# A change to a kernel

A Trainium2 kernel in Tile. Each change is traced through the code before it is run; then its result is given, and at the end why.

## The inputs

From the reference program:

~~~python
D_MODEL = 1024
BATCH = 1
SEQ = 256
DEPTH = 2
GRID_W = 64
CTX_LEN = 256
NA_HEAD_DIM = 64
NA_HEADS = D_MODEL // NA_HEAD_DIM
NA_WIDTH = NA_HEADS * NA_HEAD_DIM
NA_ROWS = 8
NA_COLS = 16
NA_QBLOCK = 128
SSM_HEAD_DIM = 64
SSM_INNER = D_MODEL
SSM_HEADS = SSM_INNER // SSM_HEAD_DIM
SSM_GROUPS = 4
SSM_STATE = 128
SSM_CONV = 5
SSM_CHUNK = 128
SSM_CONV_DIM = SSM_INNER + 2 * SSM_GROUPS * SSM_STATE
EVEN_IN = 3 * NA_WIDTH + SSM_INNER + SSM_CONV_DIM + 2 * SSM_HEADS
EVEN_MIX = NA_WIDTH + SSM_INNER
SC_WIDTH = D_MODEL
SC_CONV = 3
FFN_DIM = 256 * ((8 * D_MODEL // 3 + 255) // 256)
N_EXPERTS = 8
TOP_K = 2
EXPERT_DIM = 7 * D_MODEL // 2
MOE_BLOCK = 128
N_EVEN = (DEPTH + 1) // 2
N_ODD = DEPTH // 2
DEEPNORM_ALPHA = (2 * DEPTH) ** 0.25
DEEPNORM_BETA = (8 * DEPTH) ** -0.25
LN_EPS = 1e-5
RMS_EPS = 1e-5
kernel_name = 'hybrid_natten_ssd_shortconv_moe'
~~~

The reference program's inputs, by name, type and shape:

~~~text
x: float32 [1, 256, 1024]
c: float32 [1, 1024]
ctx: float32 [1, 256, 1024]
c_ctx: float32 [1024]
ada_w: float32 [2, 1024, 6144]
ada_b: float32 [2, 6144]
ln_g: float32 [2, 2, 1024]
ln_b: float32 [2, 2, 1024]
even_w_in: float32 [1, 1024, 6176]
na_rpb: float32 [1, 16, 15, 31]
ssm_conv_w: float32 [1, 5, 2048]
ssm_conv_b: float32 [1, 2048]
ssm_dt_bias: float32 [1, 2, 16]
ssm_a_log: float32 [1, 2, 16]
ssm_d: float32 [1, 16]
ssm_norm_w: float32 [1, 1024]
even_w_out: float32 [1, 2048, 1024]
ffn_w1: float32 [1, 1024, 2816]
ffn_w3: float32 [1, 1024, 2816]
ffn_w2: float32 [1, 2816, 1024]
sc_w_in: float32 [1, 1024, 3072]
sc_conv_w: float32 [1, 3, 1024]
sc_w_out: float32 [1, 1024, 1024]
moe_router: float32 [1, 1024, 8]
moe_w1: float32 [1, 8, 1024, 3584]
moe_w3: float32 [1, 8, 1024, 3584]
moe_w2: float32 [1, 8, 3584, 1024]
~~~

## The kernel

This version passes the check below. Parts that the changes do not touch are left out, as marked.

~~~python
from itertools import islice
import concourse.bass as bass
import concourse.tile as tile
from concourse import mybir
from concourse.masks import make_identity
F32 = mybir.dt.float32
F32R = mybir.dt.float32r
I32 = mybir.dt.int32
U32 = mybir.dt.uint32
AF = mybir.ActivationFunctionType
OP = mybir.AluOpType
AX = mybir.AxisListType
PSUM = bass.MemoryType.PSUM
DRAM = bass.MemoryType.DRAM
P = 128
D = 1024
KT = D // P
T = 256
NTT = T // P
GW = 64
ROWS = T // GW
HD = 64
HEADS = 16
NKR, NKC = 8, 16
GROUPS, HG = 4, 4
CHUNK = 128
FFN = 2816
NF = FFN // P
NE = 8
ED = 3584
NEF = ED // P
CAP = 128
ALPHA = 4 ** 0.25
EPS = 1e-5
NEG = -1e30
SPAN = 5 * 31 + GW
RAW = 2048
NRAW, MORE = 3, 6
NHI, NLO, MOREHI = 4, 4, 2
LATE = 4
EARLY = 4
RATE = 2
REST = 3
ONACT = ((0, 1), (1, 1))
LEFT = 4
X32 = 2
WIDE2 = 1
CHUNKS = ((0, 1024), (1024, 1024), (2048, 1024), (3072, 512))
class Kernel:
    def __init__(self, tc, io, out):
        self.tc, self.nc, self.io, self.out = tc, tc.nc, io, out
        self.pools = {}
    def pool(self, name, bufs=1, **kw):
        if "space" not in kw:
            kw.setdefault("side", "left")
            kw["reuse_waits"] = "tile"
        p = self.pools[name] = self.tc.tile_pool(name=name, bufs=bufs, **kw)
        return p.__enter__()
    def close(self, *names):
        for n in names:
            self.pools.pop(n).__exit__(None, None, None)
    def pad(self, pool, n):
        self.nc.vector.memset(pool.tile([P, n // 4], F32, name=f"pad{n}", bufs=1)[:, 0:1], 0.0)
    def acc(self, name="acc"):
        return self.ps.tile([P, 512], F32, name=name, tag="acc", bufs=4)
    def tmp(self, name="tmp"):
        return self.ps.tile([P, 512], F32, name=name, tag="tmp", bufs=3)
    def split(self, hi, lo, src, eng=None, heng=None):
        nc = self.nc
        if heng is None:
            self.high = nc.scalar.copy(hi, src)
        else:
            heng.tensor_copy(hi, src)
        return (eng or nc.vector).tensor_tensor(lo, src, hi.bitcast(F32), op=OP.subtract)
    def mm3(self, out, ah, al, bh, bl, start, stop):
        mm = self.nc.tensor.matmul
        mm(out, ah, bh, start=start, stop=False)
        mm(out, ah, bl, start=False, stop=False)
        mm(out, al, bh, start=False, stop=stop)
    def background(self, tasks, every):
        self.tasks, self.every, self.loads = tasks, every, 0
    def step(self):
        while self.tasks:
            if next(self.tasks[0], None) is not None:
                return
            self.tasks.pop(0)
    def drain(self):
        self.inside = True
        while self.tasks:
            self.step()
        self.inside = False
    def raw_tile(self):
        pool = next(self.special, None)
        if pool is None:
            pool = self.raws[self.nraw % len(self.raws)]
            self.nraw += 1
        return pool.tile([P, RAW], F32, name="wraw")
    def raw(self, src, kk, cols):
        r = self.raw_tile()
        if not self.inside:
            self.loads += 1
            if self.loads % self.every == 0:
                self.inside = True
                self.step()
                self.inside = False
        v = r[:, :kk * cols].rearrange("p (k c) -> p k c", k=kk)
        self.nc.sync.dma_start(v, src)
        return v
    def behind(self, later, ins):
        self.tc.add_manual_dep(later.ins, ins.ins.name, mybir.DependencyInfo(
            mybir.DependencyClass.NoSync, mybir.DependencyReason.DATA), reason="order")
    def pinned(self, ins):
        return self.tc.keep_in_program_order(ins)
    def granule(self, v):
        n, c = v.shape[1], v.shape[2]
        h = self.his[self.ngran % len(self.his)].tile([P, 1024], F32R, name="whi")
        l = self.wlo.tile([P, 1024], F32R, name="wlo")
        h, l = [t[:, :n * c].rearrange("p (k c) -> p k c", k=n) for t in (h, l)]
        self.ngran += 1
        low = self.split(h, l, v)
        if self.high_fence:
            self.behind(self.high, self.high_fence)
        if self.fences:
            self.behind(low, self.fences.pop(0))
        return h, l
    def by_feature(self, w, c0, cols, first=None):
        ahead = list(first or ())
        for c in range(c0, c0 + cols, 256):
            v = ahead.pop(0) if ahead else self.raw(w[:, :, c:c + 256], KT, 256)
            for f in range(2):
                yield self.granule(v[:, :, f * P:(f + 1) * P])
    def by_k(self, w, kk, cols, last=0):
        g = 1024 // cols
        ks = list(range(0, kk - last, RAW // cols)) + list(range(kk - last, kk + 1))
        for k0, k1 in zip(ks, ks[1:]):
            m = k1 - k0
            v = self.raw(w[:, k0:k0 + m, :], m, cols)
            for k in range(0, m, g):
                h, l = self.granule(v[:, k:k + g, :])
                for i in range(g):
                    yield k0 + k + i, h[:, i, :], l[:, i, :]
    def kpn(self, w):
        return w.rearrange("(k p) n -> p k n", p=P)
    def constants(self):
# ... lines 145 to 148 left out
        self.ident = c.tile([P, P], F32, name="ident")
        make_identity(nc, self.ident)
        self.ones = self.work.tile([P, P], F32, name="ones", bufs=1)
        nc.vector.memset(self.ones, 1.0)
        self.eps = c.tile([P, 1], F32, name="eps")
        nc.vector.memset(self.eps, EPS)
        self.ada_memory(self.work, 512)
        self.ada_bank = lambda: self.ps.tile([P, 512], F32, name="pa", tag="ada", bufs=1)
        crow = self.work.tile([16, P], F32, name="crow", bufs=1)
# ... lines 158 to 161 left out
        self.csil = c.tile([P, KT, 32], F32, name="csil")
        nc.vector.memset(self.csil, 0.0)
        nc.scalar.activation(self.csil[:, :, 0:2], pt[:, 0:16].rearrange("p (r k) -> p k r", r=2), AF.Silu)
        self.modT = [c.tile([P, 2, 48], F32, name=f"modT{i}") for i in range(2)]
    def vector_rows(self):
# ... lines 167 to 176 left out
        for s in self.vec_sets:
            rows = self.tok.tile([P, P], F32, name="vrows", bufs=2)
# ... lines 179 to 183 left out
    def vectors(self):
        nc, c = self.nc, self.const
        self.vecT = {}
        for i, (s, rows) in enumerate(zip(self.vec_sets, self.vec_rows)):
# ... lines 188 to 190 left out
            t = c.tile([P, n], F32, name=f"vecT{i}")
# ... lines 192 to 196 left out
    def ada(self, layer, m0, n, gates=(), cols=True, pin=False):
        nc, io = self.nc, self.io
        c0, c = m0 * D, n * D // 4
# ... lines 200 to 226 left out
        if gates:
            flat = self.dram.tile([4, c], F32, name=f"gates{layer}{m0}")
# ... lines 229 to 232 left out
    def steps(self, task, n):
        self.inside = True
        for _ in range(n):
            next(task)
        self.inside = False
    def ada_memory(self, pool, c):
        self.ada_bias = pool.tile([P, c], F32, name="ada_bias", bufs=1)
        self.nc.gpsimd.memset(self.ada_bias, 0.0)
        self.ada_rows = pool.tile([P, c], F32, name="ada_rows", bufs=1)
    def first_bias(self):
        self.fbias = self.tok.tile([P, 4, P], F32, name="fbias", bufs=1)
        self.nc.gpsimd.memset(self.fbias, 0.0)
        bv = self.io["ada_b"][0:1, 0:2048].rearrange("a (m q j c) -> (a m) j q c", m=2, q=4, j=2)
        for m in range(2):
            for r in range(2):
                self.nc.scalar.dma_start(self.fbias[64 * m + r:64 * m + r + 33:32], bv[m])
    def first_modulation(self, quarter):
# ... lines 250 to 262 left out
        rows = self.tok.tile([P, P], F32, name="frows", bufs=2)
# ... lines 264 to 268 left out
        mv = self.modT[0][:, :, 0:16].rearrange("p r (m k) -> p r m k", m=2)[:, :, :, h]
# ... lines 270 to 272 left out
    def even_inputs(self, quarter):
        nc = self.nc
        for k in range(2 * quarter, 2 * quarter + 2):
# ... lines 276 to 279 left out
            u = self.work.tile([P, 512], F32, name="u32", bufs=2)
# ... lines 281 to 284 left out
            self.first_high.append(self.high)
    def proj_T(self, out, w, uh, ul, n, ks=range(KT)):
        for k in ks:
            self.mm3(out[:, :n], w[0][:, k], w[1][:, k], uh[:, k, :n], ul[:, k, :n], k == 0, k == KT - 1)
        return out[:, :n]
    def proj_tok(self, w, c0, n):
        accs = [self.acc("pK") for _ in range(n // 2)]
        ks = list(self.by_k(w[:, :, c0:c0 + 256], KT, 256))
        for i in range(n):
            for k, wh, wl in ks:
                s = slice(i * P, (i + 1) * P)
                self.mm3(accs[i // 2][:, (i % 2) * 256:(i % 2 + 1) * 256], self.uh[:, k, s], self.ul[:, k, s], wh, wl,
                         k == 0, k == KT - 1)
        return [a.rearrange("p (i c) -> p i c", i=2) for a in accs]
    def conv_silu(self, p, f, ns, dst):
        nc = self.nc
        ci = self.cvp.tile([P, 2, T + 4], F32, name="ci", bufs=2)
# ... lines 302 to 304 left out
        cv = self.cvp.tile([P, 2, T], F32, name="cv", bufs=2)
# ... lines 306 to 312 left out
    def xbc_start(self, quarter):
        for wt, p in self.xbc_first:
            self.proj_T(p, wt, self.uh, self.ul, 2 * T, range(2 * quarter, 2 * quarter + 2))
    def xbc(self):
        nc = self.nc
        for blk in range(4):
            for f in range(4):
# ... lines 320 to 328 left out
                xs = self.cvp.tile([P, 2, T], F32, name="xs", bufs=2)
# ... lines 330 to 342 left out
    def dts(self):
# ... lines 344 to 346 left out
        wd = sp.tile([P, KT, 32], F32, name="wd")
        nc.gpsimd.dma_start(wd, w[:, :, 6144:6176])
        bias = sp.tile([P, 2], F32, name="dtb")
# ... lines 350 to 359 left out
        d4 = sp.tile([P, 512], F32, name="dt4")
        nc.scalar.copy(d4, p4)
        sel = sp.tile([P, 2, 2, 32], F32, name="dtsel")
# ... lines 363 to 374 left out
        self.other = sp.tile([P, P], F32, name="other")
# ... lines 376 to 380 left out
        x = sp.tile([P, CHUNK], F32, name="dx")
        nc.vector.tensor_scalar(x, p[:, :CHUNK], bias[:, 0:1], None, op0=OP.add)
        self.dtx = sp, x, bias
    def decays(self):
        nc = self.nc
        sp, x, bias = self.dtx
        row = lambda name: sp.tile([P, CHUNK], F32, name=name)
        e, z, s = row("de"), row("dz"), row("ds")
        nc.scalar.activation(e, x, AF.Abs)
        nc.scalar.activation(e, e, AF.Exp, scale=-1.0)
# ... lines 391 to 401 left out
        na = sp.tile([P, 1], F32, name="na")
# ... lines 403 to 409 left out
        self.cumd = self.dram.tile([P, CHUNK], F32, name="cumd")
        nc.gpsimd.dma_start(self.cumd, cum)
        last = sp.tile([P, 2], F32, name="last")
# ... lines 413 to 427 left out
        for j, name in enumerate(("dtc", "cumc", "remc", "farc")):
            t = self.ssd.tile([P, 2, 4, HEADS], F32, name=name)
# ... lines 430 to 437 left out
    def scan_group(self, g):
# ... lines 439 to 441 left out
        for d in range(2):
            t = sp.tile([P, 2, 4, CHUNK], F32, name=f"rb{d}", bufs=2)
# ... lines 444 to 451 left out
        cb = sp.tile([P, 2, T], F32, name="cb", bufs=1)
        nc.scalar.copy(cb, pc.rearrange("p (j i) -> p j i", j=2))
        cbm = sp.tile([P, 2, 2, P], F32, name="cbm", bufs=1)
# ... lines 455 to 458 left out
        for q in range(2):
            xw = sp.tile([P, 2, 4, HD], F32, name="xw", bufs=2)
# ... lines 461 to 467 left out
        S = sp.tile([P, 512], F32, name="S", bufs=1)
        nc.scalar.copy(S, pS)
        py = self.tmp("py")
        for h in range(4):
            col = lambda t, d, q: t[:, d, q, 4 * g + h:4 * g + h + 1]
            E = sp.tile([P, 2, 2, CHUNK], F32, name="E", bufs=2)
# ... lines 474 to 478 left out
            O = sp.tile([P, 2, P], F32, name="O", bufs=2)
            for q in range(2):
                nc.scalar.activation(O[:, q, :], rb[q][:, 1 - q, h, :], AF.Exp, bias=col(self.remc, q, q))
            M = sp.tile([P, 2, 2, P], F32, name="M", bufs=2)
            t = sp.tile([P, 2, P], F32, name="Mt", bufs=2)
# ... lines 484 to 496 left out
        for i in range(2):
# ... lines 498 to 504 left out
            for d in range(2):
                t = sp.tile([P, 4, HD], F32, name="yt", bufs=2)
# ... lines 507 to 510 left out
    def gate_norm(self):
        nc, io, sp = self.nc, self.io, self.scr
        w = self.kpn(io["even_w_in"][0])
        zs = sp.tile([P, 2, D], F32, name="zs")
# ... lines 515 to 517 left out
        ss = sp.tile([P, 2, GROUPS], F32, name="ss")
        for i in range(2):
            for g in range(GROUPS):
                yv = self.y[:, i, g * 256:(g + 1) * 256]
                nc.vector.tensor_mul(yv, yv, zs[:, i, g * 256:(g + 1) * 256])
                sq = sp.tile([P, 256], F32, name="sq", bufs=2)
                nc.scalar.activation(sq, yv, AF.Square, accum_out=ss[:, i, g:g + 1])
        nc.scalar.activation(ss, ss, AF.Sqrt, bias=self.eps, scale=1.0 / 256)
# ... lines 526 to 530 left out
    def turn_state(self, k):
        nc = self.nc
        pt = self.tmp()
        for i in range(2):
            nc.tensor.transpose(pt[:, i * P:(i + 1) * P], self.y[:, i, k * P:(k + 1) * P], self.ident)
        u = self.work.tile([P, 512], F32, name="u32", bufs=2)
        nc.vector.tensor_scalar(u[:, :T], pt[:, :T], self.vecT["norm_w"][:, k:k + 1], None, op0=OP.mult)
        self.split(self.sh[:, k, :], self.sl[:, k, :], u[:, :T])
    def values(self, blk):
        w = self.kpn(self.io["even_w_in"][0])
        c = slice(blk * 256, (blk + 1) * 256)
        for i, p in enumerate(self.proj_tok(w, 2048 + blk * 256, 4)):
            self.nc.scalar.copy(self.vtok[:, 2 * i:2 * i + 2, c], p)
    def attend_in(self, pair, wq, wk):
        nc, at = self.nc, self.att
        q = at.tile([P, T], F32, name="q", bufs=2)
        kk = at.tile([P, 2 * T], F32, name="k", bufs=2)
# ... lines 548 to 552 left out
        bias = at.tile([P, 2, 6, GW], F32, name="bias", bufs=1)
# ... lines 554 to 558 left out
    def bias_rows(self, pair):
        rpb = self.io["na_rpb"]
        rows = self.att.tile([P, 2, 224], F32, name="rows", bufs=2)
        for half in range(2):
            src = bass.AP(tensor=rpb.tensor, offset=rpb.offset + 2 * pair * 465 + (5 - half) * 31 - 48,
                          ap=[[1, GW], [465, 2], [1, SPAN]])
            self.nc.gpsimd.dma_start(rows[half * GW:(half + 1) * GW, :, :SPAN], src)
        return rows
    def attend_scores(self, q, kk, bias):
        nc, at = self.nc, self.att
        es = [None] * 4
        for i in range(2):
# ... lines 571 to 577 left out
            for h, s in enumerate(ss):
                nc.vector.tensor_tensor(s[:, :T], s[:, :T],
                                        bias[:, h, 2 - 2 * i:6 - 2 * i, :].rearrange("p r c -> p (r c)"), op=OP.add)
                m = at.tile([P, 4], F32, name="m", bufs=8)
                nc.vector.tensor_reduce(m[:, 0:1], s, axis=AX.X, op=OP.max, negate=True)
                e = at.tile([P, 512], F32, name="e", bufs=5)
# ... lines 584 to 588 left out
    def attend_out(self, pair, es):
        nc, at = self.nc, self.att
        pT = at.tile([P, 2, 4, T], F32, name="pT", bufs=1)
# ... lines 592 to 598 left out
        po = self.acc("po")
# ... lines 600 to 605 left out
    def attention(self):
        w = self.kpn(self.io["even_w_in"][0])
        wq, wk = self.by_feature(w, 0, D), self.by_feature(w, D, D)
        n = HEADS // 2
        self.rows_ahead = self.bias_rows(0)
        a = self.attend_in(0, wq, wk)
        for p in range(n):
            es = self.attend_scores(*a)
            if p + 1 < n:
                a = self.attend_in(p + 1, wq, wk)
            self.turn_state(p)
            self.attend_out(p, es)
# ... lines 618 to 622 left out
        def part(t, i, h, x):
            ah, al, k, wh, wl = x
            s = slice(i * P, (i + 1) * P)
            self.mm3(accs[i][h], ah[:, k, s], al[:, k, s], wh, wl, t == 0, t == total - 1)
# ... lines 627 to 638 left out
    def out_steps(self, todo, h):
        for ah, al, d, wk, k0, n in todo:
            for k, wh, wl in self.by_k(wk[:, :, h * 512:(h + 1) * 512], n, 512):
                yield ah, al, k + k0 + d, wh, wl
    def rstd(self, st):
        nc = self.nc
        mv = self.small.tile([P, 2], F32, name="mv", bufs=2)
        nc.vector.bn_aggr(mv, st)
        rs = self.small.tile([P, 1], F32, name="rs", bufs=2)
        nc.scalar.activation(rs, mv[:, 1:2], AF.Sqrt, bias=self.eps)
        nc.vector.reciprocal(rs, rs)
        return mv, rs
    def ready(self, func, after):
        t = self.small.tile([P, 1], F32, name="ready", bufs=1)
        self.nc.scalar.activation(t, after, func, bias=self.eps, scale=0.0)
    def residual_norm(self, accs, gate, n, factor):
        nc = self.nc
        sts = [self.small.tile([P, 2, 6], F32, name="st", bufs=2) for _ in range(NTT)]
# ... lines 657 to 663 left out
        for i in range(NTT):
            mv, rs = self.rstd(sts[i])
            nm = self.small.tile([P, 1], F32, name="nm", bufs=2)
# ... lines 667 to 673 left out
    def affine(self, pool, layer, s, nlayer, nsc, nsh):
        nc = self.nc
        li = (layer * 2 + s) * KT
        g, b = self.vecT["ln_g"][:, li:li + KT], self.vecT["ln_b"][:, li:li + KT]
        m = self.modT[nlayer][:, 0, :]
        ab = pool.tile([P, 2, KT], F32, name="ab", bufs=2)
        nc.vector.tensor_scalar_add(ab[:, 0], m[:, nsc * KT:(nsc + 1) * KT], 1.0)
        nc.vector.tensor_mul(ab[:, 1], ab[:, 0], b)
        nc.vector.tensor_add(ab[:, 1], ab[:, 1], m[:, nsh * KT:(nsh + 1) * KT])
        nc.vector.tensor_mul(ab[:, 0], ab[:, 0], g)
        return ab
    def turn(self, n, ab, hi, lo, keep=None):
        nc = self.nc
        for k in range(KT):
# ... lines 688 to 690 left out
            u = keep[:, k, :] if keep is not None else self.work.tile([P, 512], F32, name="u32", bufs=2)[:, :T]
# ... lines 692 to 695 left out
            if hi is not None:
                low = self.split(hi[:, k, :], lo[:, k, :], u)
                if k % 4 == 3:
                    self.fences.append(low)
    def norm_rows(self, layer, s, gb):
        for j, v in enumerate(("ln_g", "ln_b")):
            self.nc.sync.dma_start(gb[:, j, :], self.io[v][layer, s:s + 1, :].rearrange("a d -> (a d)")
                                   .partition_broadcast(P))
        return gb
    def keep_residual(self, n, gb, factor):
        stt = self.nc.vector.scalar_tensor_tensor
        for i in range(NTT):
            for h in range(2):
                c = slice(h * 512, (h + 1) * 512)
                r = self.h[:, i, c]
                self.pinned(stt(r, n[:, i, c], factor, gb[:, 0, c], op0=OP.mult, op1=OP.mult))
                yield
                self.pinned(stt(r, gb[:, 1, c], factor, r, op0=OP.mult, op1=OP.add))
                yield
    def ffn(self, uh, ul, hh, hl, first, later):
        nc, io = self.nc, self.io
        ws = [self.by_feature(self.kpn(io[v][0]), 0, FFN, (t,)) for v, t in zip(("ffn_w1", "ffn_w3"), first)]
        for f in range(NF):
            p = self.acc("pf")
            for j in range(2):
                self.proj_T(p[:, j * T:], next(ws[j]), uh, ul, T)
            s = self.fp.tile([P, T], F32, name="fs", bufs=2)
            nc.scalar.activation(s, p[:, :T], AF.Silu)
            nc.vector.tensor_mul(s, s, p[:, T:])
            self.split(hh[:, f, :], hl[:, f, :], s)
            next(later, None)
    def short_conv(self, uh, ul, mh, ml, first, later):
# ... lines 728 to 730 left out
        for ft in range(KT):
# ... lines 732 to 735 left out
            ci = self.fp.tile([P, T + 2], F32, name="sci", bufs=2)
            nc.gpsimd.memset(ci[:, 0:1], 0.0)
            nc.gpsimd.memset(ci[:, T + 1:T + 2], 0.0)
            gc = self.fp.tile([P, T], F32, name="sgc", bufs=2)
            nc.scalar.copy(gc, reg[0])
            nc.vector.tensor_mul(ci[:, 1:T + 1], gc, reg[1])
            cv = self.fp.tile([P, T], F32, name="scv", bufs=2)
# ... lines 743 to 749 left out
    def front(self):
        nc, io = self.nc, self.io
        two = lambda pool, name, k, n=T: (pool.tile([P, k, n], F32R, name=name + "h"),
                                          pool.tile([P, k, n], F32R, name=name + "l"))
        self.uh, self.ul = two(self.pool("u", side="right"), "u", KT, 2 * T)
        cx = self.tok = self.pool("tok")
        self.h = cx.tile([P, 2, D], F32, name="x0")
        self.hctx = cx.tile([P, 2, D], F32, name="hctx")
        xv = io["x"][0].rearrange("(i p) d -> p i d", p=P)
        self.sc1 = self.work.tile([P, 2, KT], F32, name="sc1", bufs=1)
        early = self.pool("early", EARLY)
        self.raws = [self.wraw] * NRAW + [early] * EARLY
# ... lines 762 to 785 left out
        self.raws = [self.wraw] * NRAW
        self.close("early")
        self.close("tok")
        self.vtok = self.pool("v", side="right").tile([P, 4, D], F32, name="vtok")
        self.y = self.pool("y", side="right").tile([P, 2, D], F32, name="y")
        sp = self.ssd = self.pool("ssd")
        self.xtok = sp.tile([P, 4, D], F32, name="xtok")
        self.BT = sp.tile([P, 4, T], F32, name="BT")
        self.CT = sp.tile([P, 4, T], F32, name="CT")
        self.Btok = sp.tile([P, 2, 512], F32, name="Btok")
        self.dskip = sp.tile([P, HEADS], F32, name="dskip")
        nc.gpsimd.dma_start(self.dskip, io["ssm_d"][0:1, :].rearrange("a h -> (a h)").partition_broadcast(P))
        self.tri = sp.tile([P, 2, P], F32, name="tri")
# ... lines 799 to 814 left out
        gates = gp.tile([P, 2, D], F32, name="gates")
# ... lines 816 to 824 left out
        self.raws = [self.wraw] * NRAW + [more]
        self.ah, self.al = two(self.pool("mixa"), "mixa", KT)
        at = self.att = self.pool("att")
        self.window = at.tile([P, GW], F32, name="window")
# ... lines 829 to 837 left out
        self.raws = [self.wraw] * NRAW
        self.close("att", "more0", "y", "v", "u")
        more = self.pool("more1", 4)
        self.raws = [self.wraw] * NRAW + [more] * 4
        self.special = iter([self.wraw] * 10)
        fp = self.fp = self.pool("f", side="right")
        self.h = fp.tile([P, 2, D], F32, name="h")
        nc.sync.dma_start(self.h, xv)
        n = fp.tile([P, 2, D], F32, name="n")
# ... lines 847 to 857 left out
        gb = self.norm_rows(0, 0, fp.tile([P, 2, D], F32, name="rows", bufs=1))
        hh, hl = two(f2, "fh", NF)
        gate1 = fp.tile([P, D], F32, name="gate2")
# ... lines 861 to 863 left out
        self.raws, self.nraw = [more] * 3 + [self.wraw] * NRAW, 0
# ... lines 865 to 874 left out
        gb = self.norm_rows(0, 1, fp.tile([P, 2, D], F32, name="rows", bufs=1))
# ... lines 876 to 880 left out
        self.last = self.pool("last")
        self.n = self.in_last()
        self.wide = self.pool("wide", MORE)
        self.raws, self.nraw = [self.wide] * MORE + [self.wraw] * NRAW, 0
# ... lines 885 to 894 left out
    def route_constants(self):
        nc, lp = self.nc, self.late
        self.pad(lp, 96)
        self.slots = lp.tile([P, P], F32, name="slots")
        nc.gpsimd.iota(self.slots, pattern=[[1, P]], base=0, channel_multiplier=0, allow_small_or_imprecise_dtypes=True)
        t = self.fp.tile([P, P], F32, name="before32")
# ... lines 901 to 903 left out
        self.before = lp.tile([P, P], F32R, name="before")
        nc.gpsimd.tensor_copy(self.before, t)
        self.onesr = lp.tile([P, P], F32R, name="onesr")
        nc.gpsimd.tensor_copy(self.onesr, self.ones)
        self.router = self.work.tile([P, 512], F32, name="u32", bufs=2)[:, :KT * 32].rearrange("p (k e) -> p k e", k=KT)
        nc.gpsimd.memset(self.router, 0.0)
        nc.gpsimd.dma_start(self.router[:, :, :NE], self.kpn(self.io["moe_router"][0]))
        self.groups = lp.tile([P, NE], F32, name="groups")
# ... lines 912 to 915 left out
    def in_last(self):
        return self.last.tile([P, RAW], F32, name="wraw").rearrange("p (i d) -> p i d", i=2)
    def route(self):
# ... lines 919 to 931 left out
        l4 = mo.tile([P, 512], F32, name="x32", bufs=X32)[:, :T]
# ... lines 933 to 939 left out
        lg = mo.tile([P, NTT, NE], F32, name="lg")
        self.pad(mo, 64)
        nc.vector.tensor_copy(lg, pl[:, :NTT * NE].rearrange("p (i e) -> p i e", i=NTT))
        top = mo.tile([P, NTT, 8], F32, name="top")
        idx = mo.tile([P, NTT, 8], U32, name="idx")
# ... lines 945 to 947 left out
        idf = mo.tile([P, NTT, 2], F32, name="idf")
        nc.vector.tensor_copy(idf, idx[:, :, 0:2])
        oh = mo.tile([P, NTT * 2, NE], F32, name="oh")
# ... lines 951 to 953 left out
        A = mo.tile([P, NTT, NE], F32R, name="A")
# ... lines 955 to 959 left out
        last = nc.tensor.matmul(pp[:, 8:16], self.before, A[:, 1, :], start=False, stop=True)
        with self.tc.issue_after(last.ins):
            self.steps(self.gate_task, 1)
        self.pos = mo.tile([P, NTT, NE], F32, name="pos")
        nc.vector.tensor_copy(self.pos, pp[:, 0:16].rearrange("p (i e) -> p i e", i=NTT))
        self.A = A.bitcast(F32)
        gw = mo.tile([P, NTT, 2], F32, name="gw")
# ... lines 967 to 971 left out
        go = mo.tile([P, NTT * 2, NE], F32, name="go")
        nc.vector.tensor_tensor(go, oh, gw.rearrange("p i r -> p (i r)").unsqueeze(2).to_broadcast([P, NTT * 2, NE]),
                                op=OP.mult)
        self.G = mo.tile([P, NTT, NE], F32, name="G")
# ... lines 976 to 978 left out
    def overfull(self):
# ... lines 980 to 983 left out
        cnt = mo.tile([P, NE], F32, name="cnt")
        self.pad(mo, 320)
        nc.vector.tensor_copy(cnt, pp[:, 0:8])
        big = mo.tile([P, 8], F32, name="big")
        bix = mo.tile([P, 8], U32, name="bix")
        nc.vector.max(out=big, in_=cnt)
        nc.vector.max_index(out=bix, in_max=big, in_values=cnt)
        ov = mo.tile([P, 8], F32, name="ov")
        nov = mo.tile([P, 1], F32, name="nov")
        nc.vector.tensor_scalar(ov, big, float(CAP), None, op0=OP.is_gt)
        nc.vector.tensor_reduce(nov, ov, axis=AX.X, op=OP.add)
        self.bixi = mo.tile([P, 8], I32, name="bixi")
        nc.vector.tensor_copy(self.bixi, bix)
        self.bixf = mo.tile([P, 8], F32, name="bixf")
        nc.vector.tensor_copy(self.bixf, bix)
        self.novi = mo.tile([P, 1], I32, name="novi")
        nc.vector.tensor_copy(self.novi, nov)
    def bank(self, name="bank"):
        return self.ps.tile([P, 512], F32, name=name, tag="bank", bufs=8)
    def places(self, pos, A):
        pe = self.mo.tile([P, NTT, 2, CAP], F32R, name="pe", bufs=1)
        for j, (p, a) in enumerate(zip(pos, A)):
            for i in range(NTT):
                one = self.nc.vector.tensor_scalar(pe[:, i, j, :], self.slots, p[i], a[i],
                                                   op0=OP.is_equal, op1=OP.mult)
        return pe, one
    def gathered(self, pe, k0, n, ne=2):
        banks = []
        for k in range(k0, k0 + n):
            if k % 2 == 0:
                banks.append(self.bank())
            c = slice(k * P, (k + 1) * P)
            out = banks[-1][:, k % 2 * 256:k % 2 * 256 + ne * CAP]
            for i in range(NTT):
                for j, part in enumerate((self.nh, self.nl)):
                    self.nc.tensor.matmul(out, part[:, i, c], pe[:, i, :ne].rearrange("p e c -> p (e c)"),
                                          start=(i == 0 and j == 0), stop=(i == NTT - 1 and j == 1))
        return banks
    def modulated(self, banks, k0, j, n, x32, quick=False):
        for k in range(n):
            v = banks[k // 2][:, k % 2 * 256 + j * CAP:k % 2 * 256 + (j + 1) * CAP]
            sc, sh = [self.ab[:, t, k0 + k:k0 + k + 1] for t in range(2)]
            if quick and k % 2:
                self.nc.vector.tensor_scalar(x32[:, k, :], v, sc, sh, op0=OP.mult, op1=OP.add)
            else:
                self.nc.scalar.activation(x32[:, k, :], v, AF.Identity, scale=sc, bias=sh)
    def gather(self, e, xs, quick=False):
        col = lambda t: [[t[:, i, e + j:e + j + 1] for i in range(NTT)] for j in range(2)]
        pe, one = self.places(col(self.pos), col(self.A))
        self.pair = pe, col(self.G)
        x32 = lambda n: (self.mo.tile([P, 512], F32, name="x32", bufs=X32)[:, :n * P]
                         .rearrange("p (k c) -> p k c", k=n))
        if quick:
            self.fences = [one]
            held = []
            for k0 in range(0, KT, 2):
                b = self.gathered(pe, k0, 2)
                held.append(b)
                x = x32(2)
                self.modulated(b, k0, 0, 2, x, True)
                self.fences.append(self.split(*[t[:, k0:k0 + 2, :] for t in xs[0]], x))
            yield
            for k0 in range(0, KT, 4):
# ... lines 1047 to 1049 left out
            yield
        else:
            for k0 in range(0, KT, 4):
                b = self.gathered(pe, k0, 4)
# ... lines 1054 to 1058 left out
    def rest(self, pe, G, j):
# ... lines 1060 to 1066 left out
        back = mo.tile([P, T], F32R, name="back", bufs=2)
        nc.vector.tensor_copy(back, pt[:, :T])
        gs = mo.tile([P, 1], F32, name="gs", bufs=2)
        nc.vector.tensor_copy(gs, pt[:, T:T + 1])
        return back, gs
    def weigh(self, po, gs):
        nc, mo = self.nc, self.hid
        parts = []
        for h in range(2):
            c = slice(h * 512, (h + 1) * 512)
            o = self.mo.tile([P, 512], F32, name="x32", bufs=X32)
            nc.vector.scalar_tensor_tensor(o, po[h], gs, self.gate_last[:, c], op0=OP.mult, op1=OP.mult)
            oh = mo.tile([P, 512], F32R, name="hth", bufs=2)
            ol = mo.tile([P, 512], F32R, name="htl", bufs=2)
            self.split(oh, ol, o)
            parts.append((oh, ol))
        return parts
    def combine(self, parts, back):
        nc = self.nc
        for h, (oh, ol) in enumerate(parts):
            c = slice(h * 512, (h + 1) * 512)
            for i in range(NTT):
                pc = self.bank()
                nc.tensor.matmul(pc, back[:, i * P:(i + 1) * P], oh, start=True, stop=False)
                nc.tensor.matmul(pc, back[:, i * P:(i + 1) * P], ol, start=False, stop=True)
                nc.vector.tensor_add(self.h[:, i, c], self.h[:, i, c], pc)
    def rows3(self, banks, ah, al, wh, wl, start, stop):
        mm = self.nc.tensor.matmul
        at = lambda w, b: w[:, b * 512:(b + 1) * 512]
        for b, p in enumerate(banks):
            mm(p, ah, at(wh, b), start=start, stop=False)
            mm(p, al, at(wh, b), start=False, stop=False)
        for b, p in enumerate(banks):
            mm(p, ah, at(wl, b), start=False, stop=stop)
    def up(self, w, c0, n, x, amid=None):
        banks = [self.bank() for _ in range(n // 512)]
        kk = RAW // n
        for k0 in range(0, KT, kk):
            if amid and k0 == KT // 2:
                amid()
            v = self.raw(w[:, k0:k0 + kk, c0:c0 + n], kk, n)
            for k1 in range(0, kk, 1024 // n):
                wh, wl = self.granule(v[:, k1:k1 + 1024 // n])
                for j in range(1024 // n):
                    k = k0 + k1 + j
                    self.rows3(banks, x[0][:, k], x[1][:, k], wh[:, j], wl[:, j], k == 0, k == KT - 1)
        return banks
    def down(self, w, c0, ht, po):
        n = 4 * len(ht)
        for j, wh, wl in self.by_k(w[:, c0 // P:c0 // P + n], n, D):
            th, tl = ht[j // 4]
            k = c0 // P + j
            self.rows3(po, th[:, j % 4], tl[:, j % 4], wh, wl, k == 0, k == NEF - 1)
    def turn_hidden(self, hs, n, two=True):
        nc = self.nc
        out = []
        for j0 in range(0, n // P, 4):
            pt = self.bank()
            for j in range(4):
                nc.tensor.transpose(pt[:, j * P:(j + 1) * P], hs[:, (j0 + j) * P:(j0 + j + 1) * P], self.ident)
            v = pt.rearrange("p (j c) -> p j c", j=4)
            if two:
                t = [self.hid.tile([P, 512], F32R, name=v, bufs=2).rearrange("p (j c) -> p j c", j=4)
                     for v in ("hth", "htl")]
                self.split(t[0], t[1], v)
            else:
                t = self.mo.tile([P, 512], F32, name="x32", bufs=X32).rearrange("p (j c) -> p j c", j=4)
                nc.scalar.copy(t, v)
            out.append(t)
        return out
    def gate_up(self, hs, banks):
        for b, p in enumerate(banks):
            self.nc.scalar.activation(hs[:, b * 512:(b + 1) * 512], p, AF.Silu)
    def hidden(self, hs, banks):
        for b, p in enumerate(banks):
            s = hs[:, b * 512:(b + 1) * 512]
            self.nc.vector.tensor_mul(s, s, p)
    def experts(self):
        nc, io, mo = self.nc, self.io, self.mo
        w1, w3, w2 = [io[v][0] for v in ("moe_w1", "moe_w3", "moe_w2")]
        def fetch(e):
            xs = []
            for _ in range(2):
                x2 = mo.tile([P, 2, KT * CAP], F32R, name="x2", tag="x2", bufs=3)
                xs.append([x2[:, j].rearrange("p (k c) -> p k c", k=KT) for j in range(2)])
            return xs, self.gather(e, xs, e == 0)
        xs, steps = fetch(0)
        next(steps)
        after = None
        for e in range(NE):
            wu = [self.kpn(w[e]) for w in (w1, w3)]
            wd = self.kpn(w2[e])
            po, last, x = None, None, xs[e % 2]
            for c, (c0, n) in enumerate(CHUNKS):
                def turned():
                    nonlocal last
                    last = c0 - n, self.turn_hidden(hs, n)
                first = self.up(wu[0], c0, n, x, turned if c == 1 else None)
                if e == 0 and c == 0:
                    next(steps)
                    back, gs = self.rest(*self.pair, 0)
                    self.overfull()
                    for _ in self.keep_residual(self.n, self.rows, ALPHA):
                        pass
                hs = self.hid.tile([P, 1024], F32, name="hs", bufs=1)
                self.gate_up(hs, first)
                if c == 0 and after:
                    after, parts = None, after()
                second = self.up(wu[1], c0, n, x)
                self.hidden(hs, second)
                if c > 0:
                    po = po or [self.bank(), self.bank()]
                    self.down(wd, *last, po)
                elif e > 0:
                    self.combine(*parts)
                if c > 0:
                    last = c0, self.turn_hidden(hs, n)
                if e % 2 and e + 1 < NE and c in (1, 2):
                    if c == 1:
                        xn, steps = fetch(e + 1)
                    next(steps)
                if c == 2 and e + 1 < NE:
                    nxt = self.rest(*self.pair, (e + 1) % 2)
            def after(wd=wd, last=last, po=po, gs=gs, back=back):
                self.down(wd, *last, po)
                return self.weigh(po, gs), back
            if e + 1 < NE:
                back, gs = nxt
                if e % 2:
                    xs = xn
        parts = after()
        self.combine(*parts)
        self.last_rows = self.in_last()
        nc.vector.tensor_copy(self.last_rows[:, :, 0:1], po[1][:, 0:2].unsqueeze(2))
        self.norm_rows(1, 1, self.last_rows)
        self.raws = self.ring
        self.spill()
    def spill(self):
        nc, io, mo, tc = self.nc, self.io, self.mo, self.tc
        w1, w3, w2 = [io[v][0] for v in ("moe_w1", "moe_w3", "moe_w2")]
        n = nc.values_load(self.novi[0:1, 0:1], min_val=0, max_val=3,
                           skip_runtime_bounds_check_because="512 choices hold at most three counts above 128")
        turn = mo.tile([P, 1], F32, name="turn")
        nc.vector.memset(turn, 0.0)
        with tc.For_i(0, n) as r:
            e = nc.values_load(self.bixi[0:1, bass.ds(r, 1)], min_val=0, max_val=NE - 1,
                               engines=(mybir.EngineType.SP,),
                               skip_runtime_bounds_check_because="an index among eight")
            m = mo.tile([P, 2, NE], F32, name="sm")
            nc.vector.tensor_scalar(m[:, 0], self.slots[:, 0:NE], turn, None, op0=OP.is_equal)
            nc.vector.tensor_mul(m[:, 0], m[:, 0], self.bixf)
            ef = mo.tile([P, 8], F32, name="sef")
            nc.vector.tensor_reduce(ef[:, 0:1], m[:, 0], axis=AX.X, op=OP.add)
            nc.vector.tensor_scalar(m[:, 1], self.slots[:, 0:NE], ef[:, 0:1], None, op0=OP.is_equal)
            nc.vector.tensor_scalar_add(turn, turn, 1.0)
            for i in range(NTT):
                for j, v in enumerate((self.pos, self.A, self.G)):
                    nc.vector.tensor_mul(m[:, 0], m[:, 1], v[:, i, :])
                    nc.vector.tensor_reduce(ef[:, 2 + 2 * j + i:3 + 2 * j + i], m[:, 0], axis=AX.X, op=OP.add)
            nc.vector.tensor_scalar_add(ef[:, 2:4], ef[:, 2:4], -float(CAP))
            at = lambda j: [ef[:, 2 + 2 * j + i:3 + 2 * j + i] for i in range(NTT)]
            x = mo.tile([P, 2, KT * CAP], F32R, name="x2", tag="x2", bufs=3).bitcast(F32)
            x = [x[:, 0, j * 512:(j + 1) * 512].rearrange("p (k c) -> p k c", k=4) for j in range(2)]
            pe, _ = self.places([at(0)], [at(1)])
            for k0 in range(0, KT, 4):
                self.modulated(self.gathered(pe, k0, 4, 1), k0, 0, 4, x[k0 // 4])
            back, gs = self.rest(pe, [at(2)], 0)
            po = [self.bank(), self.bank()]
            for c0 in range(0, ED, 512):
                hs = self.hid.tile([P, 1024], F32, name="hs", bufs=1)
                for use, w in ((self.gate_up, w1), (self.hidden, w3)):
                    wv = self.kpn(w[bass.ds(e, 1)].rearrange("a k n -> (a k) n"))
                    b = self.bank()
                    for k0 in range(0, KT, 4):
                        v = self.raw(wv[:, k0:k0 + 4, c0:c0 + 512], 4, 512)
                        for k in range(4):
                            nc.tensor.matmul(b, x[k0 // 4][:, k], v[:, k], start=(k0 + k == 0), stop=(k0 + k == KT - 1))
                    use(hs, [b])
                wv = self.kpn(w2[bass.ds(e, 1)].rearrange("a k n -> (a k) n"))
                th, = self.turn_hidden(hs, 512, False)
                for k0 in range(0, 4, 2):
                    k1 = c0 // P + k0
                    v = self.raw(wv[:, k1:k1 + 2, :], 2, D)
                    for k in range(2):
                        for h in range(2):
                            nc.tensor.matmul(po[h], th[:, k0 + k], v[:, k, h * 512:(h + 1) * 512],
                                             start=(k1 + k == 0), stop=(k1 + k == NEF - 1))
            self.combine(self.weigh(po, gs), back)
    def back_end(self):
        nc, io = self.nc, self.io
        mo = self.mo = self.pool("moe")
        self.h = mo.tile([P, 2, D], F32, name="hl")
        self.nh = mo.tile([P, 2, D], F32R, name="nh")
        self.nl = mo.tile([P, 2, D], F32R, name="nl")
# ... lines 1261 to 1263 left out
        self.ps = self.pool("ps2", 8, space=PSUM, reuse_waits="tile")
        self.tmp = self.acc = self.bank
        self.rows = self.norm_rows(1, 0, mo.tile([P, 2, D], F32, name="rows", tag="x2", bufs=3))
        wide2 = self.pool("wide2", WIDE2)
        self.hid = self.pool("hid")
        self.his = self.his + [self.pool("whi2", MOREHI)] * MOREHI
        ring = [self.raws[(self.nraw + j) % len(self.raws)] for j in range(len(self.raws))]
        self.ring = ring[:-1] + [wide2] * WIDE2 + ring[-1:]
        self.raws, self.nraw = self.ring[:-1] + [self.last] + self.ring[-1:], 0
        self.experts()
        self.last_norm(self.last_rows)
    def last_norm(self, gb):
        nc = self.nc
        ov = self.out[0].rearrange("(i p) d -> p i d", p=P)
        sm = lambda name, n: self.small.tile([P, NTT, n], F32, name=name, bufs=1)
        mv, rs, nm = sm("mv2", 2), sm("rs2", 1), sm("nm2", 1)
        for i in range(NTT):
            st = self.small.tile([P, 2, 6], F32, name="st", bufs=2)
            for h in range(2):
                nc.vector.bn_stats(st[:, h, :], self.h[:, i, h * 512:(h + 1) * 512])
            nc.vector.bn_aggr(mv[:, i], st)
        nc.scalar.activation(rs, mv[:, :, 1:2], AF.Sqrt, bias=self.eps)
        nc.vector.reciprocal(rs, rs)
        nc.vector.scalar_tensor_tensor(nm, mv[:, :, 0:1], -1.0, rs, op0=OP.mult, op1=OP.mult)
        for i, h in ((0, 0), (0, 1), (1, 0), (1, 1)):
            s = slice(h * 512, (h + 1) * 512)
            r = self.h[:, i, s]
            if i == h:
                eng = nc.vector if i else nc.gpsimd
                nc.scalar.activation(r, r, AF.Identity, scale=rs[:, i], bias=nm[:, i])
                eng.tensor_tensor(r, r, gb[:, 0, s], op=OP.mult)
                eng.tensor_tensor(r, r, gb[:, 1, s], op=OP.add)
            else:
                nc.vector.scalar_tensor_tensor(r, r, mv[:, i, 0:1], gb[:, 0, s], op0=OP.subtract, op1=OP.mult)
                nc.vector.scalar_tensor_tensor(r, r, rs[:, i], gb[:, 1, s], op0=OP.mult, op1=OP.add)
            nc.sync.dma_start(ov[:, i, s], r)
    def run(self):
        self.const = self.pool("const")
        self.small = self.pool("small", 2)
        self.work = self.pool("work", 2, side="right")
        self.dram = self.pool("dram", 1, space=DRAM)
        self.ps = self.pool("ps", 4, space=PSUM)
        self.wraw = self.pool("wraw", NRAW)
        self.raws, self.nraw, self.special = [self.wraw], 0, iter(())
        self.ngran, self.fences, self.high_fence, self.first_high = 0, [], None, []
        self.tasks, self.every, self.loads, self.inside = [], 1, 0, False
        self.his = [self.pool("whi", NHI)] * NHI
        self.wlo = self.pool("wlo", NLO)
        self.gate_last = self.const.tile([P, D], F32, name="gate_last")
        self.constants()
        self.front()
        self.back_end()
        self.close(*list(self.pools)[::-1])
def tile_backbone(tc, io, out):
    Kernel(tc, io, out).run()
_INS = ['x', 'c', 'ctx', 'c_ctx', 'ada_w', 'ada_b', 'ln_g', 'ln_b', 'even_w_in', 'na_rpb', 'ssm_conv_w', 'ssm_conv_b',
        'ssm_dt_bias', 'ssm_a_log', 'ssm_d', 'ssm_norm_w', 'even_w_out', 'ffn_w1', 'ffn_w3', 'ffn_w2', 'sc_w_in',
        'sc_conv_w', 'sc_w_out', 'moe_router', 'moe_w1', 'moe_w3', 'moe_w2']
_OUTS = [((1, 256, 1024), 'float32')]
def kernel(**inputs):
# ... lines 1324 to 1327 left out
    from concourse.bass_utils import run_bass_kernel_spmd as _run
    nc = _bacc.Bacc("TRN2", target_bir_lowering=False, num_devices=1)
    arrays, args, outs = {}, {}, []
    for name in _INS:
        a = _np.ascontiguousarray(inputs[name])
        arrays[f"in_{name}_dram"] = a
        args[name] = nc.dram_tensor(f"in_{name}_dram", a.shape, _mybir.dt.from_np(a.dtype), kind="ExternalInput").ap()
    for i, (shape, dtype) in enumerate(_OUTS):
        dt = _mybir.dt.from_np(_np.dtype(dtype))
        outs.append(nc.dram_tensor(f"out_{i}_dram", shape, dt, kind="ExternalOutput").ap())
    with _tile.TileContext(nc, schedule_with_timeline_sim=True) as tc:
        tile_backbone(tc, args, outs[0])
    r = _run(nc, [arrays], core_ids=[0])
# ... lines 1341 to 1343 left out
~~~

## The check

Each version is built for the chip and then run in the instruction-level simulator with its race detector on. The run must end, and the outputs must be finite and agree with the reference within bounds. A version can fail by a data race, a semaphore race, a deadlock, NaN or inf, wrong values, a read of memory that it has not written, or a refusal by the build. The simulator fills memory that was never written with NaN and refuses most reads of bytes that still belong to an earlier tile. Tile gives a tile its slot at its first write; tiles of one tag take their slots in the order in which the code first writes them, while other ready work may be reordered; a deadlock over slots is found when the kernel is built.

## Change 1, to the kernel above

~~~diff
--- before.py
+++ after.py
@@ -72,8 +72,10 @@
         else:
             heng.tensor_copy(hi, src)
         return (eng or nc.vector).tensor_tensor(lo, src, hi.bitcast(F32), op=OP.subtract)
-    def mm3(self, out, ah, al, bh, bl, start, stop):
+    def mm3(self, out, ah, al, bh, bl, start, stop, pin=False):
         mm = self.nc.tensor.matmul
+        if pin:
+            mm = lambda *a, **k: self.pinned(self.nc.tensor.matmul(*a, **k))
         mm(out, ah, bh, start=start, stop=False)
         mm(out, ah, bl, start=False, stop=False)
         mm(out, al, bh, start=False, stop=stop)
@@ -1079,11 +1081,11 @@
             oh = mo.tile([P, 512], F32R, name="hth", bufs=2)
             ol = mo.tile([P, 512], F32R, name="htl", bufs=2)
             self.split(oh, ol, o)
-            parts.append((oh, ol))
+            parts.append((h, oh, ol))
         return parts
     def combine(self, parts, back):
         nc = self.nc
-        for h, (oh, ol) in enumerate(parts):
+        for h, oh, ol in parts:
             c = slice(h * 512, (h + 1) * 512)
             for i in range(NTT):
                 pc = self.bank()
@@ -1117,6 +1119,13 @@
             th, tl = ht[j // 4]
             k = c0 // P + j
             self.rows3(po, th[:, j % 4], tl[:, j % 4], wh, wl, k == 0, k == NEF - 1)
+    def down_last(self, w, c0, ht, po):
+        ks = [x for x in self.by_k(w[:, c0 // P:c0 // P + 4], 4, D)]
+        th, tl = ht
+        for h in range(2):
+            for j, wh, wl in ks:
+                s = slice(h * 512, (h + 1) * 512)
+                self.mm3(po[h], th[:, j], tl[:, j], wh[:, s], wl[:, s], False, j == 3)
     def turn_hidden(self, hs, n, two=True):
         nc = self.nc
         out = []
@@ -1194,13 +1203,16 @@
                 back, gs = nxt
                 if e % 2:
                     xs = xn
-        parts = after()
-        self.combine(*parts)
+        c0, (ht,) = last
+        self.down_last(wd, c0, ht, po)
+        self.raws = self.ring
+        self.spill()
+        parts = self.weigh(po, gs)
+        self.combine(parts, back)
+        self.ready(AF.Sqrt, parts[1][1][:, 0:1].bitcast(F32))
         self.last_rows = self.in_last()
         nc.vector.tensor_copy(self.last_rows[:, :, 0:1], po[1][:, 0:2].unsqueeze(2))
         self.norm_rows(1, 1, self.last_rows)
-        self.raws = self.ring
-        self.spill()
     def spill(self):
         nc, io, mo, tc = self.nc, self.io, self.mo, self.tc
         w1, w3, w2 = [io[v][0] for v in ("moe_w1", "moe_w3", "moe_w2")]
@@ -1285,18 +1297,17 @@
         nc.scalar.activation(rs, mv[:, :, 1:2], AF.Sqrt, bias=self.eps)
         nc.vector.reciprocal(rs, rs)
         nc.vector.scalar_tensor_tensor(nm, mv[:, :, 0:1], -1.0, rs, op0=OP.mult, op1=OP.mult)
-        for i, h in ((0, 0), (0, 1), (1, 0), (1, 1)):
+        for i, h in ((0, 0), (1, 0), (0, 1), (1, 1)):
             s = slice(h * 512, (h + 1) * 512)
-            r = self.h[:, i, s]
-            if i == h:
-                eng = nc.vector if i else nc.gpsimd
-                nc.scalar.activation(r, r, AF.Identity, scale=rs[:, i], bias=nm[:, i])
-                eng.tensor_tensor(r, r, gb[:, 0, s], op=OP.mult)
-                eng.tensor_tensor(r, r, gb[:, 1, s], op=OP.add)
+            r = v = self.h[:, i, s]
+            if h == 0:
+                nc.vector.scalar_tensor_tensor(v, r, mv[:, i, 0:1], gb[:, 0, s], op0=OP.subtract, op1=OP.mult)
+                nc.vector.scalar_tensor_tensor(v, v, rs[:, i], gb[:, 1, s], op0=OP.mult, op1=OP.add)
             else:
-                nc.vector.scalar_tensor_tensor(r, r, mv[:, i, 0:1], gb[:, 0, s], op0=OP.subtract, op1=OP.mult)
-                nc.vector.scalar_tensor_tensor(r, r, rs[:, i], gb[:, 1, s], op0=OP.mult, op1=OP.add)
-            nc.sync.dma_start(ov[:, i, s], r)
+                nc.scalar.activation(v, r, AF.Identity, scale=rs[:, i], bias=nm[:, i])
+                nc.vector.tensor_tensor(v, v, gb[:, 0, s], op=OP.mult)
+                nc.vector.tensor_tensor(v, v, gb[:, 1, s], op=OP.add)
+            nc.sync.dma_start(ov[:, i, s], v)
     def run(self):
         self.const = self.pool("const")
         self.small = self.pool("small", 2)
~~~

### Trace

1. The hunks in order.
- `mm3` gains `pin`; no printed call passes it.
- `weigh` returns `(h, oh, ol)` and `combine` unpacks three items; tags `hth`, `htl` (bufs=2).
- New `down_last`: four granules from `by_k` held at once (`whi`, `wlo`), matmuls into `po[0]`, then `po[1]`.
- Tail of `experts`: `down_last`, then `self.raws = self.ring` and `spill()`, then `weigh(po, gs)`, `combine(parts, back)`, a new `ready`, then `last_rows`. Touches PSUM tag `bank` (bufs=8), `back` and `gs` (bufs=2), `x32`, `hs`, `x2`, `wraw`, `ready`.
- `last_norm`: new order of (i, h), engines chosen by `h`, GpSimd dropped.

2. `mm3`, `weigh`, `combine`. With `pin=False`, `mm` is unchanged. The callers of `combine` are `self.combine(*parts)`, fed by `return self.weigh(po, gs), back`, the one in `spill`, and the new tail. All pass the output of `weigh`, so the triples match, with h = 0, 1.

3. `down_last` by hand. At e = 7, c = 3, `last = 3072, turn_hidden(hs, 512)` holds one pair, so `(ht,)` unpacks. `c0 // P` = 24, rows 24 to 27, and NEF = 28. In `by_k`, g = 1 and `ks` = [0, 2] + [4], giving two raw loads of [P, 2, 1024] and four granules, j = 0..3. `wh` is [P, 1024], and `wh[:, s]` is 512 columns, one bank. `start` is False throughout; the group was opened at k == 0 in c = 1. `stop` falls on j == 3 (k = 27). The three products are hi·hi, hi·lo, lo·hi, as in `rows3`.

4. Do four live granules fit? `wlo` has `NLO` = 4 slots, and all four are read again in the h = 1 pass. Four are needed and four exist; the earlier granules belong to `up` and `down` calls whose matmuls need nothing from `down_last`. `his` has 4 + 2 entries, and four consecutive granules take at most four from `whi` (4 slots). This closes.

5. What now lives across the loop? `po[0]` and `po[1]` are written before `with tc.For_i(0, n)` and read after it by `weigh` and by `tensor_copy(..., po[1][:, 0:2]...)`. `gs` and `back` of expert 7 are written in `rest` at e = 6, c = 2, and read after the loop. Before the change only the `po[1]` read was printed near the loop, and it stood ahead of `spill()`, so no bank of tag `bank` was held. Six of eight banks are now left for the body.

6. Does the body fit in six banks? Trip by hand, counting live banks including the two outer ones.
- `gathered(pe, 0, 4, 1)` takes two banks (k = 0, 2): 4 live. `modulated` reads them and they free. The same holds for k0 = 4.
- `rest` takes `pt` (its allocation is left out); it frees after the copies into `back` and `gs`.
- Inner `po`: two banks, first written at c0 = 0 and live to the inner `weigh`: 4 live.
- Each c0 trip (0, ..., 3072) takes `b` for w1, `b` for w3, and `pt` in `turn_hidden`. Each is read by the step that follows, so even with all three live the total is 7.
- `combine` takes four `pc`, after the inner `po` is read by `weigh`: 2 + 4 = 6.
Slots come from a free pool at first write, so the count of live tiles decides. The peak need is within 8. Whether Tile adds constraints for a tag shared across a loop edge, the Trainium skill does not say.

7. `back` and `gs`, bufs=2 each. Expert 6's pair is read by `after()` and `combine` at e = 7, c = 0, and frees there. Expert 7's pair holds one slot through the loop. The body's `rest` takes the other slot, and its readers `weigh` and `combine` lie in the same trip. Need 2, have 2, with no margin. On a second trip the same traced tile is rewritten after the back-edge barrier. The outer tile is not released until its post-loop read, so it is not overwritten.

8. Other tags in the body. `hth`/`htl`: `ht` is read last by `down_last`, ahead of the loop, so both slots are free for the inner `weigh`. `hs` (bufs=1) was last read by `turn_hidden` at c = 3. `x32` has no outer tile live. `x2` (bufs=3): `self.rows` ended at e = 0, and the `xs` tiles end with `up` at e = 7. `self.last_rows` is now first written after the loop, and `self.ring` excludes `self.last`, so the body does not ask for that slot.

9. Is the open state of `po` disturbed? The Trainium skill, PSUM — Partial Sum Buffer, states that a first matmul clears written-bits only in the bank holding its output, and leaves data alone. The body's matmuls go to other banks, because two live tiles do not share one, and `po` receives no matmul after `down_last`. The data read by `weigh` is the finished sum.

10. Values. `spill` reads `novi`, `bixi`, `bixf`, `pos`, `A`, `G`, `ab`, `nh`, `nl`, all written by e = 0. It adds into `self.h`, which `keep_residual` wrote at e = 0. Expert 7's addition now follows the spill additions; only the rounding order changes. `after` of e = 7 is never called, and `wd`, `po`, `gs`, `back` still hold expert 7's values; for `gs` and `back` this is because `if e + 1 < NE` skips the reassignment.

11. `ready`. `parts[1][1]` is `oh` of h = 1, written by `split` in `weigh`; [P, 1] SBUF read as fp32, output [P, 1], `bias=self.eps`, `scale=0.0`. The result is sqrt(1e-5), finite since `oh` is finite. Its ScalarE neighbours are the copies in `split` before and the Sqrt in `last_norm` after. Tile orders the read after the write. The reads of `po[h]` and `pc` are VectorE against earlier TensorE writes, each with one PSUM tensor input.

12. `last_norm`. h = 0: (r − mean)·g, then ·rs + b, for i = 0, 1. h = 1: r·rs + nm, then ·g, + b. Both equal the layer norm, and all four quarters are stored. The statistics of each `i` read `self.h[:, i]` before the in-place writes to it, through the dependence on `rs` and `mv`. `gb` is filled entirely by `norm_rows(1, 1, ...)` after the small copy into column 0. All SBUF inputs start at partition 0.

13. Left out: part of `rest`, `back_end`, `experts`' helpers `gather` and `overfull`; they are not guessed at.

14. Weighing. No fault follows from the printed lines. The riskiest new access is the post-loop read of `po`, `gs` and `back`, held across `For_i`. It is closed by `bufs=8` in `bank` against a peak of 7, and by `bufs=2` on `back` and `gs` against a need of 2. The residual risk is a slot deadlock at build from tiles of a shared tag living across the loop. The forecast is a pass.

Verdict before the run: it passes the check (chance of passing: 57 in 100).

### Result

The version deadlocked.

~~~text
DeadlockException: Deadlock detected!
Tile bank_16417 (needed by I-16378, BassTileLoopBlock from kernel.py::1223) is waiting for a slot of tag 'bank' (without tag= or offset=, a tile's tag is its name) of pool 'ps2' (bufs=8); only 2 of that tag's slots are held (by bank_15736, bank_15737), but this control-flow block can't start until as many are free as its body uses.
If the tiles on a line above must be live at the same time, raise bufs= for their tag or give some of them another tag.
  line 1349, in kernel: with _tile.TileContext(nc, schedule_with_timeline_sim=True) as tc:
~~~

## Trying a fix

The message says that the loop block of `spill` needs slots of tag `bank` (bufs=8) for body tiles such as `bank_16417`, while `bank_15736` and `bank_15737` hold two. That pair is likely `po`: the tail runs `spill()` between `down_last` and the `po` reads by `weigh` and the `last_rows` copy. The block starts only with every slot its body uses free; the body writes at least 4 + 2 + 7·3 + 4 = 31 `bank` tiles, so it must be using more than the six left. Step 6 counted live tiles instead. The `po` readers wait behind the loop, and the loop waits for them. The moved `self.spill()` set this off. Here both readers are moved ahead of the loop. Moving only `weigh` would hold both `hth` and `htl` slots, which the body's `weigh` also needs, so `combine` moves too, and `ready`, placed behind the loop, is given something other than `parts` to read.

~~~diff
--- before.py
+++ after.py
@@ -1206,12 +1206,12 @@
         c0, (ht,) = last
         self.down_last(wd, c0, ht, po)
-        self.raws = self.ring
-        self.spill()
         parts = self.weigh(po, gs)
         self.combine(parts, back)
-        self.ready(AF.Sqrt, parts[1][1][:, 0:1].bitcast(F32))
         self.last_rows = self.in_last()
         nc.vector.tensor_copy(self.last_rows[:, :, 0:1], po[1][:, 0:2].unsqueeze(2))
         self.norm_rows(1, 1, self.last_rows)
+        self.raws = self.ring
+        self.spill()
+        self.ready(AF.Sqrt, self.h[:, 1, D - 1:D])
     def spill(self):
         nc, io, mo, tc = self.nc, self.io, self.mo, self.tc
~~~

No `bank`, `hth`, `htl`, `back` or `gs` tile of the outer code is read after the loop, so the block can find its slots free, as in the passing kernel. `last_rows` lives across it again, in a pool that `self.ring` excludes. `ready` reads a finite, written column of `self.h`. The remaining risk is `down_last`, whose four held granules need all four `wlo` slots, and anything else the build error hid; both look sound. Chance of passing: 87 in 100.

The patched version passed the check.

The run confirms that the loop block builds once `weigh`, `combine` and the `last_rows` copy stand ahead of `spill()`; the patched version was not run on a chip. The patch cures the fault. It gives up running the spill loop before expert 7's output is weighed and combined, and `ready` now reads `self.h`. The claim that moving only `weigh` would block on `hth` and `htl` was not run alone. No other printed place needs mending.

## Why change 1 failed

The rule comes from the message: a control-flow block cannot start until as many slots of a tag are free as its body uses, and a count of tiles live at once does not decide that. In the kernel before the change, `after()`, `combine` and the `po[1]` copy all stood before `spill()`, so no `bank` tile lived across the loop.

On a chip. The build stops while the instructions are being ordered, so no program exists and nothing reaches a chip.

The trace in hindsight. Step 5 found the place: two banks held across `For_i`. Step 6 closed it wrongly: "Slots come from a free pool at first write, so the count of live tiles decides." Its peak of 7 (2 outer, 5 inner) recounts correctly, but it assumed without checking that a loop body can enter with only its own peak live count free. Step 14 then called the access "closed by `bufs=8` in `bank` against a peak of 7", while naming a slot deadlock as the residual risk.

A body that draws many more tiles than the six slots left, with the readers of the two held tiles behind the loop, called for a deadlock forecast.

Step 5 also omitted that `weigh`, through the last `after()`, read `po` before the old loop. Step 7's closing of `back` and `gs` across the loop was not tested; the patched version holds neither across it.

To carry over. When a change moves a `tc.For_i` loop between a tile's write and its last read, check whether the body allocates from the same tag. Do not compare the slots left free at entry with the body's peak live count: when the body draws more tiles than are free, it may need up to all `bufs` slots. Here a body of at least 31 tiles built with 8 slots free and deadlocked with 6.
